# A change to a kernel

A Trainium2 kernel in raw Bass. Each change is traced through the code before it is run; then its result is given, and at the end why.

## The inputs

From the reference program:

~~~python
D_MODEL = 2048
BATCH = 1
SEQ = 256
DEPTH = 1
N_META = 16
SSM_WIDTH = D_MODEL // 2
SSM_GROUP = 16
SSM_GROUPS = SSM_WIDTH // SSM_GROUP
SSM_STATE = 64
DT_MIN = 1e-3
DT_MAX = 1e-1
HEAD_DIM = 128
N_HEADS = (D_MODEL // 2) // HEAD_DIM
N_KV_HEADS = 2
ATTN_WIDTH = N_HEADS * HEAD_DIM
KV_WIDTH = N_KV_HEADS * HEAD_DIM
WINDOW = 128
BLOCK = 128
N_BRANCH = 2
IN_COLS = SSM_WIDTH + ATTN_WIDTH + 2 * KV_WIDTH + N_BRANCH * D_MODEL
PEER_HEADS = 8
PEER_KEYS = 128
PEER_N_EXPERTS = PEER_KEYS * PEER_KEYS
PEER_QDIM = 256
PEER_TOPK = 16
PEER_TOKEN_BLOCK = 256
NORM_EPS = 1e-6
NEG_INF = -1e30
kernel_name = "hybrid_s5_swa_peer_encoder"
_drawn_inputs = setup_inputs
def setup_inputs(seed: int = 0) -> dict:
    key = jax.random.key(seed)
    ks = jax.random.split(key, 28)
    f32 = jnp.float32
    def nrm(k, shape, scale):
        return jax.random.normal(k, shape, f32) * scale
    G, P, C = SSM_GROUPS, SSM_STATE, SSM_GROUP
    n = jnp.arange(P, dtype=f32)
    return {
        "x": nrm(ks[0], (BATCH, SEQ, D_MODEL), 1.0),
        "meta_tokens": nrm(ks[1], (N_META, D_MODEL), 1.0),
        "norm_mix": 1.0 + nrm(ks[2], (DEPTH, D_MODEL), 0.05),
        "w_in": nrm(ks[3], (DEPTH, D_MODEL, IN_COLS), D_MODEL ** -0.5),
        "b_gate": nrm(ks[4], (DEPTH, N_BRANCH * D_MODEL), 0.02),
        "ssm_lam_re": -0.5 + nrm(ks[5], (DEPTH, 2, G, P), 0.01),
        "ssm_lam_im": math.pi * n + nrm(ks[6], (DEPTH, 2, G, P), 0.01),
        "ssm_log_dt": jax.random.uniform(ks[7], (DEPTH, 2, G), f32, math.log(DT_MIN), math.log(DT_MAX)),
        "ssm_b_re": nrm(ks[8], (DEPTH, 2, G, P, C), (2.0 * C) ** -0.5),
        "ssm_b_im": nrm(ks[9], (DEPTH, 2, G, P, C), (2.0 * C) ** -0.5),
        "ssm_c_re": nrm(ks[10], (DEPTH, 2, G, C, P), 0.5),
        "ssm_c_im": nrm(ks[11], (DEPTH, 2, G, C, P), 0.5),
        "ssm_d": nrm(ks[12], (DEPTH, SSM_WIDTH), 1.0),
        "ssm_w_glu": nrm(ks[13], (DEPTH, SSM_WIDTH, SSM_WIDTH), SSM_WIDTH ** -0.5),
        "ssm_b_glu": nrm(ks[14], (DEPTH, SSM_WIDTH), 0.02),
        "attn_sink": nrm(ks[15], (DEPTH, N_HEADS), 1.0),
        "w_proj_ssm": nrm(ks[16], (DEPTH, SSM_WIDTH, D_MODEL), SSM_WIDTH ** -0.5),
        "w_proj_attn": nrm(ks[17], (DEPTH, ATTN_WIDTH, D_MODEL), ATTN_WIDTH ** -0.5),
        "w_out": nrm(ks[18], (DEPTH, D_MODEL, D_MODEL), D_MODEL ** -0.5),
        "norm_ffn": 1.0 + nrm(ks[19], (DEPTH, D_MODEL), 0.05),
        "peer_w_q": nrm(ks[20], (DEPTH, D_MODEL, PEER_HEADS * PEER_QDIM), D_MODEL ** -0.5),
        "peer_k1": nrm(ks[21], (DEPTH, PEER_HEADS, PEER_KEYS, PEER_QDIM // 2), (PEER_QDIM // 2) ** -0.5),
        "peer_k2": nrm(ks[22], (DEPTH, PEER_HEADS, PEER_KEYS, PEER_QDIM // 2), (PEER_QDIM // 2) ** -0.5),
        "peer_u": nrm(ks[23], (DEPTH, PEER_N_EXPERTS, D_MODEL), D_MODEL ** -0.5),
        "peer_v": nrm(ks[24], (DEPTH, PEER_N_EXPERTS, D_MODEL), 0.5),
        "norm_final": 1.0 + nrm(ks[25], (D_MODEL,), 0.05),
    }
def setup_inputs(seed=0):
    import zlib
    import numpy as np
    out = dict(_drawn_inputs(seed))
    spreads = {}
    factors = {'b_gate': 5.237, 'ssm_lam_re': 6.799, 'ssm_b_glu': 5.101, 'attn_sink': 5.299}
    for name, (base, spread) in spreads.items():
        noise = np.random.default_rng([zlib.crc32(name.encode()), seed]).standard_normal(out[name].shape)
        drawn = base * np.exp(spread * noise) if base else spread * noise
        out[name] = __import__('jax').numpy.asarray(drawn.astype(out[name].dtype))
    for name, factor in factors.items():
        out[name] = (out[name] * factor).astype(out[name].dtype)
    return out
~~~

## The kernel

This version passes the check below. Parts that the changes do not touch are left out, as marked.

~~~python
from contextlib import ExitStack
import concourse.bass as bass
from concourse import mybir
import numpy as np
F32 = mybir.dt.float32
F32R = mybir.dt.float32r
U32 = mybir.dt.uint32
ALU = mybir.AluOpType
ACT = mybir.ActivationFunctionType
AX_X = mybir.AxisListType.X
P = 128
D = 2048
KT = D // P
META, SEQ = 16, 256
L = META + SEQ
TT = SEQ // P
SSM_W, GROUPS, GC, ST = 1024, 64, 16, 64
CT = SSM_W // P
NST = 2 * GROUPS * ST // P
SPC = NST // CT
HEADS, KVH, HD = 8, 2, 128
WINDOW = 128
GATES = 2 * D // P
PH, NK, TOPK = 8, 128, 16
EPS = 1e-6
RING = 4
# ... lines 27 to 30 left out
UV = 4
W_UK, W_V, W_Q, W_GATE, W_GLU, W_PROJ, W_OUT, W_PQ, W_END = 0, 10, 12, 20, 52, 56, 72, 88, 104
COLS, _at = {}, 0
# ... lines 34 to 36 left out
    COLS[_name] = (_at, _at + _n)
    _at += _n
NPAR = _at
# ... lines 40 to 42 left out
KEPT = SEQ // 2 + 1
WHOLE = 6
EARLY = 2
TO_ML = 1212
TURN = 3
# ... lines 48 to 53 stand in the diff
    with top:
        def sem(name):
            return top.enter_context(nc.semaphore(name))
        def sbt(stack, name, shape, dt=F32):
            return stack.enter_context(nc.sbuf_tensor(name, shape, dt))
        def over(*tensors):
            with ExitStack() as its:
                got = [sbt(its, name, shape, F32R) for name, shape in tensors]
            return got
        prm = sbt(top, "prm", [P, NPAR])
# ... lines 64 to 66 left out
        ring = sbt(top, "ring", [P, RING, D])
        hLx, = over(("hLx", [P, KT, SEQ]))
        xn = sbt(top, "xn", [P, TT, D])
        wh1, = over(("wh1", [P, 2, D]))
        ybH, yaH = over(("ybH", [P, HEADS, SEQ]), ("yaH", [P, CT, SEQ]))
        hs2 = sbt(top, "hs2", [P, TT, D])
        st = sbt(top, "st", [P, 16])
# ... lines 74 to 84 left out
        _, wh3 = over(("to_wh3", [P, 6 * D - (KT * L + 10 * L + KVH * HD + (HEADS + CT) * SEQ)]), ("wh3", [P, 2, D]))
# ... lines 86 to 143 left out
        exp_ = ExitStack()
        uv = sbt(exp_, "uv", [P, UV, 2, D])
        h2T = sbt(exp_, "h2T", [P, KT, SEQ])
        keyt = sbt(exp_, "keyt", [P, PH, 2, NK])
        gfin_q = sbt(exp_, "gfin_q", [P, 512])
        eid = sbt(exp_, "eid", [P, PAIRS, 2 * TOPK], U32)
        eidT = sbt(exp_, "eidT", [P, PAIRS, 2 * TOPK], U32)
        gw = sbt(exp_, "gw", [P, PAIRS, 2 * TOPK])
        sums = sbt(exp_, "sums", [P, 4, 32])
        av = sbt(exp_, "av", [P, 2, 2 * TOPK])
        ga = sbt(exp_, "ga", [P, 2, 2 * TOPK])
# ... lines 155 to 161 stand in the diff
        kr = sbt(exp_, "kr", [P, 2 * NK])
        tv = sbt(exp_, "tv", [P, 3, TOPK])
        ti = sbt(exp_, "ti", [P, 3, TOPK], U32)
        tif = sbt(exp_, "tif", [P, 4, TOPK])
        tq = sbt(exp_, "tq", [P, 2, TOPK], U32)
# ... lines 167 to 178 stand in the diff
        def col(name, a=0, b=None):
            lo, hi = COLS[name]
            return prm[:, lo + a:hi if b is None else lo + b]
# ... lines 182 to 187 stand in the diff
            return low_ring[:, n % RING, :].rearrange("p (m c) -> p m c", m=m, c=c)
        def high_slot(n):
            return (wh1 if n < W_GATE else wh2 if n < W_OUT or n % 4 < 2 else wh3)[:, n % 2, :]
# ... lines 191 to 199 left out
        s_x = [sem(f"s_x{t}") for t in range(TT + 1)]
        s_w = [sem(f"s_w{i}") for i in range(RING)]
        s_wdone = sem("s_wdone")
# ... lines 203 to 253 left out
        s_qp = sem("s_qp")
        s_ps, s_psc = sem("s_ps"), sem("s_psc")
        s_tk, s_gm, s_gex, s_eid = sem("s_tk"), sem("s_gm"), sem("s_gex"), sem("s_eid")
        s_u = [sem(f"s_u{i}") for i in range(UV)]
        s_vv = [sem(f"s_vv{i}") for i in range(UV)]
        s_dot = sem("s_dot")
        s_gl = sem("s_gl")
        s_eT, s_wp, s_wT, s_z, s_zero = sem("s_eT"), sem("s_wp"), sem("s_wT"), sem("s_z"), sem("s_zero")
        s_ex = sem("s_ex")
# ... lines 263 to 268 stand in the diff
        FIRST_MINUS = (((2, 0), (2, 1)), ((3, 0), (3, 1)), ((4, 0),), ((4, 1),), ((5, 0),), ((5, 1),), (), ((6, 0), (6, 1)))
        FIRST_OUT = ((0,), (1,), (2,), (), (3,), (), (4,), ())
        PPL = SPC
# ... lines 272 to 274 left out
        CHOSEN = [(0, 0)] + [c for g in range(PH // 2) for c in ((0, 2 * g + 1), (1, 2 * g), (1, 2 * g + 1), (0, 2 * g + 2)) if c[1] < PH]
        def chosen(T, h):
            return CHOSEN.index((T, h))
        def chosen_in(g):
# ... lines 279 to 284 stand in the diff
            return (b, t - k) if t >= k else (b - 1, t - k + PPL)
        def place(t):
            return t // PPC, t % 2, t % PPC // 2
        def units(t):
            cc, way, jp = place(t)
            return slice(4 * jp + way, 4 * jp + way + 3, 2)
        def after(b, t):
            return (b, 1) if t < PPC else (b + 1, 0)
        flat_ring = ring[:, :, :].rearrange("p r d -> p (r d)")
        def whole(T):
            at = (0, 2 * D - WHOLE * P, 4 * D - 2 * WHOLE * P, 4 * D - WHOLE * P)[T % RING]
# ... lines 296 to 306 left out
        def _(sp):
# ... lines 308 to 341 left out
            for n in range(W_OUT + 8, W_PQ):
# ... lines 343 to 347 left out
                if n == W_OUT + 10:
                    sp.dma_start(uv[:, 2, 1, :], W[W_PQ + 1, :, :]).then_inc(s_pq, 16)
                if n == W_OUT + 12:
                    sp.dma_start(gffn_b, gffn).then_inc(s_gbd, 16)
                if n == W_OUT + 13:
                    sp.dma_start(keyt[:, :, :, :].rearrange("p h s n -> p (h s n)"), keys).then_inc(s_key, 16)
                if n == W_OUT + 14:
                    for q in range(4):
                        sp.dma_start(gfin_q[32 * q:32 * q + 32, :], gfin[32 * q:32 * q + 32, 512 * q:512 * (q + 1)]).then_inc(s_gfd, 16)
            sp.wait_ge(s_front, 1)
            sp.dma_start(w_third, W[W_PQ + 2, :, :].rearrange("p (k c) -> p k c", c=P)).then_inc(s_third, 16)
            for s in range(RING):
                sp.wait_ge(s_wdone, W_PQ + s + 1)
                sp.dma_start(ring[:, s, :], W[W_PQ + 3 + s, :, :]).then_inc(s_w[s], 16)
            with sp.Fori(0, 2) as i:
                for s in range(RING):
                    sp.wait_ge(s_wdone, W_PQ + 8 + s + RING * i)
                    sp.dma_start(ring[:, s, :], W[bass.ds(W_PQ + 7 + s + RING * i, 1), :, :].rearrange("a p n -> (a p) n")
# ... lines 366 to 371 stand in the diff
                    sp.wait_ge(s_fin, 4 * t + 2 * half + 2)
                    for n in range(4):
                        at = slice(1024 * half, 1024 * (half + 1))
                        sp.dma_start(rows_out[t, n, :, 2 * half:2 * half + 2, :],
                                     xn[32 * n:32 * n + 32, t, at].rearrange("p (j i) -> p j i", j=2)).then_inc(s_out, 16)
            sp.wait_ge(s_out, 8 * 16 * TT)
        @block.gpsimd
        def _(pool):
            pool.sem_inc(s_msum, 2)
            pool.wait_ge(s_high, 1)
            pool.tensor_tensor(low_ring[:, 0, :], ring[:, 0, :], high_slot(0), ALU.subtract).then_inc(s_first, 1)
            pool.wait_ge(s_hL, 4 + KT)
            pool.wait_ge(s_xs, TT)
            pool.wait_ge(s_sq, 3)
            pool.tensor_tensor(hX, hH[:, KT - WHOLE:KT, META:L], hL[:, KT - WHOLE:KT, META:L], ALU.add).then_inc(s_hf, 1)
# ... lines 387 to 406 left out
            with pool.Fori(0, KT // 4) as i:
                for q in range(4):
                    pool.wait_ge(s_pm, 3 + q + 4 * i)
                    pool.tensor_tensor(fresh[:, q, :], gated[:, q % 2, 0, :], gated[:, q % 2, 1, :], ALU.add).then_inc(s_msum, 1)
                    pool.wait_ge(s_mh, 1 + q + 4 * i)
                    pool.tensor_tensor(flat(mL[:, bass.ds(q + 4 * i, 1), :]), fresh[:, q, :],
                                       flat(mH[:, bass.ds(q + 4 * i, 1), :]), ALU.subtract).then_inc(s_mT, 1)
            pool.wait_ge(s_wdone, RING + W_PQ)
            def input_rows_of(p, i):
                T, h, j = p // 4, 2 * (p % 4) + i // TOPK, i % TOPK
                m = PICKS * p + i
                if j == 0:
                    pool.wait_ge(s_eid, chosen(T, h) + 1)
                if p == 0 and i == 1:
                    pool.wait_ge(s_rows, TT)
                if p == 0 and i == 2:
# ... lines 423 to 436 stand in the diff
                        input_rows_of(p, i)
                    if p:
                        output_rows_of(p - 1, i)
                    if p == 0 and i == 8:
                        pool.wait_ge(s_wdone, RING + W_PQ + 3)
                        pool.memset(zd[:, :, :], 0.0).then_inc(s_zero, 1)
        @block.scalar
        def _(act):
# ... lines 445 to 451 left out
            act.sem_inc(s_qp, 2)
# ... lines 453 to 482 left out
            for m in range(W_V):
# ... lines 484 to 489 left out
                if m < CT:
                    for j in range(4):
                        for q in range(2):
                            at = 64 * (j % 2) + 32 * q
# ... lines 494 to 664 left out
            def square(T):
                act.wait_ge(s_hs, 4 + 7 + T)
                spare = sct[:, PH:2 * PH, :].rearrange("p h n -> p (h n)") if T else uv[:, 1, 1, :]
# ... lines 668 to 679 left out
            def peer_query(q, pair):
                act.wait_ge(s_wdone, RING + W_PQ + 1 + q + 4 * pair)
                nc.scalar.activation(qp[:, q % 2, :], ps[:, 4 + q % 2, 0:SEQ], ACT.Copy).then_inc(s_qp, 1)
            def peer_scores(hh, pair):
                act.wait_ge(s_ps, hh + 2 * pair + 1)
                act.wait_ge(s_nf, 2)
                for T in range(TT):
                    ins = nc.scalar.activation(flat(sct[:, bass.ds(T * PH + hh + 2 * pair, 1), :]),
                                               ps[:, 6 + hh, T * 2 * NK:(T + 1) * 2 * NK], ACT.Copy, scale=st[:, 2 + T:3 + T])
                ins.then_inc(s_psc, 1)
            def gate_exp(k):
                T, h = CHOSEN[k]
                act.wait_ge(s_gm, k + 1)
                nc.scalar.activation(gw[:, pair_of(T, h), TOPK * (h % 2):TOPK * (h % 2 + 1)], tv[:, 2, :], ACT.Exp, bias=gsum[:, 0:1],
                                     accum_out=gsum[:, 1:2]).then_inc(s_gex, 1)
            for q in range(2):
                act.wait_ge(s_fp, q + 1)
                nc.scalar.activation(qp[:, q, 0:P], ps[:, 2 + q, 0:P], ACT.Copy).then_inc(s_fq, 1)
            act.wait_ge(s_fp, 3)
            act.wait_ge(s_nf, 1)
            nc.scalar.activation(sct0[:, :], ps[:, 0, 0:2 * NK], ACT.Copy, scale=st[:, 2:3]).then_inc(s_fq, 1)
# ... lines 701 to 703 left out
            for q in range(2):
                act.wait_ge(s_wdone, RING + W_PQ + 1 + q)
                nc.scalar.activation(qp[:, q, P:SEQ], ps[:, 2 + q, P:SEQ], ACT.Copy).then_inc(s_qp, 1)
            root(1)
            act.wait_ge(s_ps, 1)
            act.wait_ge(s_nf, 2)
            nc.scalar.activation(sct[:, PH, :], ps[:, 6, 2 * NK:4 * NK], ACT.Copy, scale=st[:, 3:4]).then_inc(s_psc, 1)
# ... lines 711 to 758 stand in the diff
        def _(dve):
            dve.sem_inc(s_cpl, 16)
            dve.sem_inc(s_kbs, 2)
# ... lines 762 to 769 left out
            dve.sem_inc(s_dot, UV)
# ... lines 771 to 1149 left out
            def select(n, src=None):
# ... lines 1151 to 1153 left out
                def tl(ins):
                    k[0] += 1
                    ins.then_inc(s_tk, 1)
                    dve.wait_ge(s_tk, n * TK + k[0])
# ... lines 1158 to 1166 left out
                def cols_(ap):
                    return ap.rearrange("p (o a) -> p o a", o=1).broadcast_to([P, TOPK, TOPK])
                yield tl(nc.vector.tensor_tensor(cand[:, :, :], rows_(tv[:, 0, :]), cols_(tv[:, 1, :]), ALU.add))
                cf, of = cand[:, :, :].rearrange("p a b -> p (a b)"), oh[:, :, :].rearrange("p a b -> p (a b)")
                for ins in top16(tv[:, 2, :], ti[:, 2, :], cf, of):
                    yield tl(ins)
                nc.vector.tensor_scalar(gsum[:, 0:1], tv[:, 2, 0:1], -1.0, None, ALU.mult).then_inc(s_gm, 1)
                yield tl(nc.vector.tensor_scalar(tq[:, 0, :], ti[:, 2, :], 4, None, ALU.logical_shift_right))
                yield tl(nc.vector.tensor_scalar(tq[:, 1, :], ti[:, 2, :], TOPK - 1, None, ALU.bitwise_and))
                for s in range(2):
# ... lines 1177 to 1185 stand in the diff
                yield tl(nc.vector.tensor_scalar(gw[:, pair_of(T, h), at], gw[:, pair_of(T, h), at], gsum[:, 2:3], None, ALU.mult))
                assert k[0] == TK, k[0]
                if h % 2:
                    dve.wait_ge(s_eid, n + 1)
# ... lines 1190 to 1198 stand in the diff
                    dve.wait_ge(s_zero, 1)
                if p >= 2:
                    dve.wait_ge(s_ex, UV + PICKS * (p - 1))
                for b in range(4):
                    rows_ = slice(32 * b, 32 * b + 32)
                    ins = nc.vector.tensor_copy(zd[rows_, s, :].rearrange("p (s x) -> p s x", x=129)[:, :, 8 * b:8 * b + 97:32],
# ... lines 1205 to 1219 stand in the diff
                pass
            dve.wait_ge(s_wdone, RING + W_PQ)
            with_x(3, 1)
# ... lines 1223 to 1250 stand in the diff
            pe.sem_inc(s_wdone, RING)
            pe.sem_inc(s_bu, PPL)
            pe.sem_inc(s_y, PPL)
            pe.sem_inc(s_ex, UV)
            pe.sem_inc(s_gh, 2)
            pe.sem_inc(s_kb, 2)
            def weights_in(n0, i=0):
                pe.wait_ge(s_w[n0 % RING], 16 * (nth_load(n0) + 1) + 16 * i)
# ... lines 1259 to 1523 left out
            def last_out(c, k, T):
                n = W_OUT + 4 * c + k // 4
                wh, wl = whigh(n, 4, 512), wlow(n, 4, 512)
                dst, at = ps[:, 2 * ((c + 1) % 2) + T, :], slice(T * P, (T + 1) * P)
# ... lines 1528 to 1578 left out
            for half in range(2):
                pe.wait_ge(s_fq, half + 1)
                ins = nc.tensor.matmul(ps[:, 0, half * NK:(half + 1) * NK], qp[:, half, 0:P], keyt[:, 0, half, :],
                                       start=True, stop=True)
            ins.then_inc(s_fp, 1)
# ... lines 1584 to 1591 stand in the diff
            pe.wait_ge(s_fq, 3)
            residual(0, 0)
            pe.wait_ge(s_h2T, 4 + KT + 4)
            for q in range(2):
                head0(1, q, range(12, KT)).then_inc(s_wdone, 1)
            residual(0, 1)
            def peer_query(q, pair, part):
                third = (q, pair) == (2, 0)
                if part == 0:
                    if third:
                        pe.wait_ge(s_third, 16)
                    else:
                        weights_in(W_PQ + q - 3, pair)
                    pe.wait_ge(s_qp, 1 + q + 4 * pair)
                w = w_third if third else wtile(W_PQ + q - 3, KT, P)
                for k in range(8 * part, 8 * part + 8):
                    ins = nc.tensor.matmul(ps[:, 4 + q % 2, 0:SEQ], w[:, k, :], h2T[:, k, :], start=(k == 0), stop=(k == KT - 1))
                if part:
                    ins.then_inc(s_wdone, 1)
            def peer_scores(q, pair):
                hh, half = q // 2, q % 2
                pe.wait_ge(s_key, 16)
                pe.wait_ge(s_qp, 3 + q + 4 * pair)
                if half == 0:
                    pe.wait_ge(s_psc, 1 + hh + 2 * pair)
                for T in range(TT):
                    ins = nc.tensor.matmul(ps[:, 6 + hh, T * 2 * NK + half * NK:T * 2 * NK + (half + 1) * NK],
                                           qp[:, half, T * P:(T + 1) * P],
                                           keyt[:, bass.ds(2 * pair + hh, 1), half, :].rearrange("p a n -> p (a n)"),
                                           start=True, stop=True)
                if half:
                    ins.then_inc(s_ps, 1)
            for half in range(2):
                pe.wait_ge(s_qp, 3 + half)
                ins = nc.tensor.matmul(ps[:, 6, (2 + half) * NK:(3 + half) * NK], qp[:, half, P:SEQ], keyt[:, 0, half, :],
                                       start=True, stop=True)
            ins.then_inc(s_ps, 1)
            for n in range(2, 4):
                residual(0, n)
            for part in range(2):
                peer_query(2, 0, part)
            def picked(p, r):
# ... lines 1634 to 1668 stand in the diff
    f = lambda n: np.asarray(a[n], np.float32) if np.asarray(a[n]).dtype != np.float32 else np.asarray(a[n])
    w_in = f("w_in")[0]
    def tiles(w):
        k, n = w.shape
        return w.reshape(k // P, P, n // P, P).transpose(2, 1, 0, 3).reshape(n // P, P, k)
    def rows(w, c):
        k, n = w.shape
        m = D // c
        return w.reshape(k // P // m, m, P, n // c, c).transpose(3, 0, 2, 1, 4).reshape(-1, P, D)
# ... lines 1678 to 1692 left out
    alibi = np.concatenate([np.zeros((SEQ, META), np.float32), bias], 1).reshape(TT, P, L).transpose(1, 0, 2).reshape(P, TT * L)
# ... lines 1694 to 1698 left out
        np.broadcast_to(np.arange(L, dtype=np.float32), (P, L)), np.eye(P, dtype=np.float32), alibi,
        np.broadcast_to(np.arange(TOPK, dtype=np.float32), (P, TOPK)), column(f("norm_ffn")[0], KT)], axis=1)
# ... lines 1701 to 1725 left out
~~~

## The check

Each version is built for the chip and then run in the instruction-level simulator with its race detector on. The run must end, and the outputs must be finite and agree with the reference within bounds. A version can fail by a data race, a semaphore race, a deadlock, NaN or inf, wrong values, a read of memory that it has not written, or a refusal by the build. The simulator fills memory that was never written with NaN and refuses most reads of bytes that still belong to an earlier tile. The race detector takes semaphore waits and drains, with what follows from them, as order. Queue order serves between TensorE's matmuls and transposes, except in the row-tile case below; on another engine it does not order a compute instruction's write after an earlier compute instruction's read, whatever the distance. It also counts as data races, when nothing orders them, two engines on one PSUM bank and 32-partition quadrant, reads included; two matmuls from different row tiles of one tiling mode into one bank and quadrant; and two Pool instructions in which different Q7 cores both read or both write the same 16 partitions, the cores being counted from each operand's start partition. A wait on an engine's compute instruction covers its earlier compute instructions. Most reads of SBUF or PSUM bytes last written under another tensor's name are refused, padding included.

## Change 1, to the kernel above

~~~diff
--- before.py
+++ after.py
@@ -48,6 +48,9 @@
 PAIRS = TT * PH // 2
 PICKS = 2 * TOPK
 ZW = 8 * 129
+XT = 32
+E0 = NK - XT
+SEG = 8
 PART = (KT - WHOLE) // 2
 def build(nc, W, keys, par, bw, cw, meta, x, gffn, gfin, u_tab, v_tab, out):
     top = ExitStack()
@@ -155,7 +158,10 @@
         wp = sbt(exp_, "wp", [P, 2, 2 * TOPK])
         wT = sbt(exp_, "wT", [P, 2, 32])
         fin = sbt(exp_, "fin", [P, TT, 16])
-        sbt(exp_, "to_sct0", [P, 352])
+        e2f = sbt(exp_, "e2f", [P, TT, PH * TOPK])
+        kept = sbt(exp_, "kept", [P, 2 * TOPK], U32)
+        wm = sbt(exp_, "wm", [P, 2 * TOPK])
+        sbt(exp_, "to_sct0", [P, 32])
         sct0 = sbt(exp_, "sct0", [P, 2 * NK])
         qp = sbt(exp_, "qp", [P, 2, SEQ])
         ks = sbt(exp_, "ks", [P, 2 * NK])
@@ -167,12 +173,26 @@
         cand = sbt(exp_, "cand", [P, TOPK, TOPK])
         oh = sbt(exp_, "oh", [P, TOPK, TOPK])
         gsum = sbt(exp_, "gsum", [P, 4])
-        sbt(exp_, "to_over_mL", [P, 384])
-        over_mL = sbt(exp_, "over_mL", [P, KT, SEQ])
+        e1f = sbt(exp_, "e1f", [P, TT, PH * TOPK])
+        sbt(exp_, "to_late", [P, 128])
+        late = sbt(exp_, "late", [P, 2 * ZW + SEG * SEQ])
+        over_mL = late[:, 0:KT * SEQ].rearrange("p (k t) -> p k t", k=KT)
         w_third = over_mL[:, :, 0:P]
-        zd = over_mL[:, :, :].rearrange("p k t -> p (k t)")[:, 0:2 * ZW].rearrange("p (s z) -> p s z", s=2)
+        zd = late[:, 0:2 * ZW].rearrange("p (s z) -> p s z", s=2)
         sct = sbt(exp_, "sct", [P, TT * PH, 2 * NK])
         exp_.close()
+        acts = [late[:, 2 * ZW:2 * ZW + SEG * SEQ].rearrange("p (i t) -> p i t", i=SEG),
+                hs2[:, 0, :].rearrange("p (i t) -> p i t", i=SEG),
+                keyt[:, :, :, :].rearrange("p h s n -> p h (s n)"),
+                sct[:, 0:PH, :]]
+        def act_tile(i):
+            return acts[i // SEG][:, i % SEG, :]
+        h2flat = h2T[:, :, :].rearrange("p k t -> p (k t)")
+        oh2 = h2flat[:, 0:2 * 8 * NK].rearrange("p (s t n) -> p s t n", s=2, t=8)
+        half0 = h2flat[:, D:2 * D]
+        sct1 = sct[:, PH:2 * PH, :].rearrange("p h n -> p (h n)")
+        eTs = sct1[:, 0:TT * 3 * P].rearrange("p (t k n) -> p t k n", t=TT, k=3)
+        oh1 = sct1[:, TT * 3 * P:TT * 3 * P + 2 * 8 * XT].rearrange("p (s t n) -> p s t n", s=2, t=8)
         gffn_b = uv[:, 1, 0, :]
         w_head0 = uv[:, 2, :, :].rearrange("p q (m c) -> p q m c", c=P)
         ps = top.enter_context(nc.psum_tensor("ps", [P, 8, 512], F32))
@@ -182,6 +202,8 @@
         ident = col("ident")
         iota = col("iota")
         alibi = col("alibi").rearrange("p (b t) -> p b t", b=TT)
+        scales, roots_on = col("alibi", 0, SEQ), col("alibi", SEQ, 2 * SEQ).rearrange("p (t n) -> p t n", t=TT)
+        ones = prm[:, COLS["lam_re"][0]:COLS["lam_re"][0] + P]
         def wtile(n, m, c):
             return ring[:, n % RING, :].rearrange("p (m c) -> p m c", m=m, c=c)
         def wlow(n, m, c):
@@ -263,6 +285,8 @@
         s_sums, s_tot = sem("s_sums"), sem("s_tot")
         s_fsq, s_frt, s_fin, s_out = (sem(n) for n in ("s_fsq", "s_frt", "s_fin", "s_out"))
         s_fcp = sem("s_fcp")
+        s_dt, s_du, s_dm, s_da, s_ar, s_ag = (sem(n) for n in ("s_dt", "s_du", "s_dm", "s_da", "s_ar", "s_ag"))
+        s_oh, s_g, s_aw, s_dvd, s_qe = (sem(n) for n in ("s_oh", "s_g", "s_aw", "s_dvd", "s_qe"))
         LAG = 2
         PICKS_FROM = 4
         FIRST_HALVES = ((), ((2, 0), (2, 1)), ((3, 0),), ((3, 1),), ((4, 0),), ((4, 1),), ((5, 0),), ((5, 1),))
@@ -279,6 +303,23 @@
             return range(1 + 4 * g, min(5 + 4 * g, len(CHOSEN)))
         def pair_of(T, h):
             return T * (PH // 2) + h // 2
+        PQ_LOADS = (16, 15, 15, 15)
+        def dense_load(k):
+            return PQ_LOADS[k % 2] + k // 2 + 1 if k < XT else PQ_LOADS[k % RING] + (XT // 2 if k % RING < 2 else 0) + (k - XT) // RING + 1
+        ROUNDS = 4 * (XT + 1)
+        EARLY_ROUNDS = 8
+        PACK = PICKS + ROUNDS - EARLY_ROUNDS
+        def rounds_at(at):
+            return range(at - PICKS + EARLY_ROUNDS, min(at - PICKS + EARLY_ROUNDS + 1, ROUNDS)) if at >= PICKS else range(0)
+        def chunk_at(c):
+            return PACK + 1 + 4 * c // 3
+        def halves_by(at):
+            return max(0, min(64, 3 * (at - PACK - 1) // 2))
+        DENSE_V = PACK + 2 + 44
+        def quarter_at(n):
+            return DENSE_V + 16 * (n + 1)
+        def bank_at(b):
+            return PACK + 5 + 2 * (4 * b + 3) // 3
         block = top.enter_context(nc.Block())
         BODIES = CT // 2
         def behind(b, t, k):
@@ -366,6 +407,21 @@
                                  ).then_inc(s_w[s], 16)
             sp.wait_ge(s_wdone, W_PQ + 16)
             sp.dma_start(ring[:, 0, :], W[W_PQ + 15, :, :]).then_inc(s_w[0], 16)
+            for i in range(XT):
+                if i < 2:
+                    sp.wait_ge(s_wdone, RING + W_PQ + 16)
+                else:
+                    sp.wait_ge(s_dt, 4 * (i - 2) + 4)
+                sp.dma_start(ring[:, i % 2, :], u_tab[(E0 + i) * NK:(E0 + i + 1) * NK, :]).then_inc(s_w[i % 2], 16)
+            for k in range(XT):
+                n, m = k // SEG, k % SEG
+                if k < RING:
+                    sp.wait_ge(s_dm, 4 * XT)
+                else:
+                    sp.wait_ge(s_dvd, k - RING + 1)
+                rows4 = slice((E0 + 4 * m) * NK, (E0 + 4 * m + 4) * NK)
+                sp.dma_start(ring[:, k % RING, :].rearrange("p (i c) -> p i c", i=4),
+                             v_tab[rows4, 512 * n:512 * (n + 1)].rearrange("(i p) c -> p i c", p=P)).then_inc(s_w[k % RING], 16)
             rows_out = out.rearrange("(t c j) (n i) -> t n c j i", t=TT, j=4, n=4)
             for t in range(TT):
                 for half in range(2):
@@ -423,14 +479,17 @@
                     pool.wait_ge(s_wdone, RING + W_PQ + 2)
                 pool.wait_ge(s_dot, m + 1)
                 pool.indirect_dma_start(uv[:, m % UV, 0, :], None, u_tab,
-                                        bass.IndirectOffsetOnAxis(ap=eid[:, p, i:i + 1], axis=0)).then_inc(s_u[m % UV], 16)
+                                        bass.IndirectOffsetOnAxis(ap=eid[:, p, i:i + 1], axis=0),
+                                        bounds_check=E0 * NK - 1, oob_is_err=False).then_inc(s_u[m % UV], 16)
             def output_rows_of(p, r):
                 m = PICKS * p + r
                 if r == 0:
                     pool.wait_ge(s_eT, p + 1)
                 pool.wait_ge(s_ex, m + 1)
+                last = (E0 if m >= UV else NK) * NK - 1
                 pool.indirect_dma_start(uv[:, m % UV, 1, :], None, v_tab,
-                                        bass.IndirectOffsetOnAxis(ap=eidT[:, p, r:r + 1], axis=0)).then_inc(s_vv[m % UV], 16)
+                                        bass.IndirectOffsetOnAxis(ap=eidT[:, p, r:r + 1], axis=0),
+                                        bounds_check=last, oob_is_err=False).then_inc(s_vv[m % UV], 16)
             for p in range(PAIRS + 1):
                 for i in range(PICKS):
                     if p < PAIRS:
@@ -711,48 +770,103 @@
             def gelus(p, hh):
                 act.wait_ge(s_dot, UV + PICKS * p + TOPK * (hh + 1))
                 if p >= 2:
-                    act.wait_ge(s_wp, p - 1)
+                    act.wait_ge(s_wp, 4 * (p - 1))
                 at = slice(TOPK * hh, TOPK * (hh + 1))
                 nc.scalar.activation(ga[:, p % 2, at], av[:, p % 2, at], ACT.Gelu_apprx_tanh, scale=st[:, 2 + p // 4:3 + p // 4]
                                      ).then_inc(s_gl, 1)
+            def half_kept(at):
+                for j in range(4):
+                    if at:
+                        act.wait_ge(s_tot, j + 2)
+                    else:
+                        act.wait_ge(s_ex, UV + PICKS * 4)
+                    nc.scalar.activation(half0[:, 512 * j:512 * (j + 1)], ps[:, at + j, :], ACT.Copy).then_inc(s_fcp, 1)
             def squares_of(T):
-                if T == 0:
-                    act.wait_ge(s_ex, UV + PICKS * 4)
-                    for j in range(4):
-                        nc.scalar.activation(hs2[:, 0, 512 * j:512 * (j + 1)], ps[:, j, :], ACT.Copy).then_inc(s_fcp, 1)
-                else:
+                if T:
                     nc.scalar.activation(st[:, 14:15], st[:, 9:10], ACT.Sqrt)
-                spare = hs2 if T else xn
                 for j in range(4):
                     if T:
                         act.wait_ge(s_ex, UV + PICKS * PAIRS - 3 + j)
-                    nc.scalar.activation(spare[:, T, 512 * j:512 * (j + 1)], ps[:, 4 * T + j, :], ACT.Square,
-                                         accum_out=fin[:, T, j:j + 1]).then_inc(s_fsq, 1)
+                    nc.scalar.activation(hs2[:, 1, 512 * j:512 * (j + 1)] if T else xn[:, 0, 512 * j:512 * (j + 1)], ps[:, (0 if T else 4) + j, :],
+                                         ACT.Square, accum_out=fin[:, T, j:j + 1]).then_inc(s_fsq, 1)
+            def turned_rows(n):
+                i, c = n // 4, n % 4
+                if i < XT:
+                    act.wait_ge(s_dt, n + 1)
+                    if i >= 2:
+                        act.wait_ge(s_dm, 4 * (i - 2) + c + 1)
+                    nc.scalar.activation(ring[:, 2 + i % 2, 512 * c:512 * (c + 1)], ps[:, 4 + n % 2, :], ACT.Copy).then_inc(s_du, 1)
+                if i and c == 3:
+                    act.wait_ge(s_dm, 4 * i)
+                    if i - 1 >= 3 * SEG:
+                        act.wait_ge(s_tk, (chosen(0, PH - 1) + 1) * 31)
+                    nc.scalar.activation(act_tile(i - 1), ps[:, 6 + (i - 1) % 2, 0:SEQ], ACT.Copy).then_inc(s_da, 1)
+            def act_gelu(k):
+                act.wait_ge(s_ar, k + 1)
+                nc.scalar.activation(acts[k], acts[k], ACT.Gelu_apprx_tanh).then_inc(s_ag, 1)
             def roots_of(T):
                 act.wait_ge(s_frt, T + 1)
                 nc.scalar.activation(fin[:, T, 8:12], fin[:, T, 4:8], ACT.Sqrt).then_inc(s_fsq, 1)
             peer_query(2, 0)
             peer_query(3, 0)
             peer_scores(1, 0)
-            for p in range(PAIRS):
+            act.wait_ge(s_tot, 1)
+            nc.scalar.activation(scales, ps[:, 4, SEQ:2 * SEQ], ACT.Copy).then_inc(s_ag, 1)
+            peer_query(0, 1)
+            peer_query(1, 1)
+            gate_exp(1)
+            peer_query(2, 1)
+            peer_scores(0, 1)
+            peer_query(3, 1)
+            peer_query(0, 2)
+            peer_scores(1, 1)
+            gate_exp(2)
+            peer_query(1, 2)
+            gelus(0, 0)
+            peer_query(2, 2)
+            peer_scores(0, 2)
+            peer_query(3, 2)
+            gate_exp(3)
+            peer_query(0, 3)
+            peer_scores(1, 2)
+            peer_query(1, 3)
+            peer_query(2, 3)
+            peer_scores(0, 3)
+            gate_exp(4)
+            peer_query(3, 3)
+            peer_scores(1, 3)
+            for n in range(EARLY_ROUNDS):
+                turned_rows(n)
+            for p in range(1, PAIRS + 1):
                 exps = list(chosen_in(p)) if p < PH // 2 else []
                 for i in range(PICKS):
-                    if p and i == 1:
+                    at = PICKS * p + i
+                    if i == 0:
                         gelus(p - 1, 1)
+                        if p == PAIRS // 2 + 1:
+                            half_kept(0)
+                    for n in rounds_at(at):
+                        turned_rows(n)
+                        if n % (4 * SEG) == 8 and n > 4 * SEG:
+                            act_gelu(n // (4 * SEG) - 1)
                     if i % 8 == 5 and i // 8 < len(exps):
                         gate_exp(exps[i // 8])
-                    if i == TOPK + 1:
+                    if i == TOPK + 1 and p < PAIRS:
                         gelus(p, 0)
-                    if p < PH // 2 - 1:
-                        if i in (5, 9, 13, 17):
-                            peer_query((i - 5) // 4, p + 1)
-                        if i in (12, 20):
-                            peer_scores((i - 12) // 8, p + 1)
-                    if p == PAIRS // 2 + 1 and i == 3:
+                    if at == PACK:
+                        for T in range(TT):
+                            act.wait_ge(s_dt, 4 * XT + T + 1)
+                            nc.scalar.activation(eTs[:, T], ps[:, 4 + T, 0:3 * P].rearrange("p (k n) -> p k n", k=3), ACT.Copy).then_inc(s_du, 1)
+                        act_gelu(XT // SEG - 1)
+                    for n in range(4):
+                        if at == quarter_at(n):
+                            act.wait_ge(s_dvd, SEG * (n + 1))
+                            nc.scalar.activation(xn[:, 0, 512 * n:512 * (n + 1)], ps[:, 4 + 2 * (n % 2), :], ACT.Copy).then_inc(s_qe, 1)
+                    if at == quarter_at(3) + 3:
+                        half_kept(4)
                         squares_of(0)
-                    if p == PAIRS // 2 + 1 and i == 8:
+                    if p == PAIRS and i == PICKS - 4:
                         roots_of(0)
-            gelus(PAIRS - 1, 1)
             squares_of(1)
             roots_of(1)
         @block.vector
@@ -1177,9 +1291,10 @@
                     yield tl(nc.vector.tensor_copy(tif[:, 2 + s, :], tq[:, s, :]))
                     yield tl(nc.vector.tensor_tensor(oh[:, :, :], rows_(tif[:, 2 + s, :]), cols_(col("iota16")), ALU.is_equal))
                     yield tl(nc.vector.tensor_tensor(oh[:, :, :], oh[:, :, :], cols_(tif[:, s, :]), ALU.mult))
-                    yield tl(nc.vector.tensor_reduce(tif[:, 2 + s, :], oh[:, :, :], AX_X, ALU.add))
+                    yield tl(nc.vector.tensor_reduce((e1f, e2f)[s][:, T, TOPK * h:TOPK * (h + 1)], oh[:, :, :], AX_X, ALU.add))
                 at = slice(TOPK * (h % 2), TOPK * (h % 2 + 1))
-                nc.vector.scalar_tensor_tensor(eid[:, pair_of(T, h), at], tif[:, 2, :], float(NK), tif[:, 3, :], ALU.mult, ALU.add
+                nc.vector.scalar_tensor_tensor(eid[:, pair_of(T, h), at], e1f[:, T, TOPK * h:TOPK * (h + 1)], float(NK),
+                                               e2f[:, T, TOPK * h:TOPK * (h + 1)], ALU.mult, ALU.add
                                                ).then_inc(s_eid, 1)
                 dve.wait_ge(s_gex, n + 1)
                 yield tl(nc.vector.reciprocal(gsum[:, 2:3], gsum[:, 1:2]))
@@ -1190,9 +1305,13 @@
                     nc.vector.transpose(eidT[:, pair_of(T, h), :], eid[:, pair_of(T, h), :]).then_inc(s_eT, 1)
             def weights(p):
                 s = p % 2
+                nc.vector.tensor_scalar(kept[:, :], eid[:, p, :], float(E0 * NK), None, ALU.is_lt).then_inc(s_wp, 1)
+                nc.vector.memset(wp[:, s, :], 0.0).then_inc(s_wp, 1)
                 dve.wait_ge(s_gl, 2 * p + 2)
-                nc.vector.tensor_tensor(wp[:, s, :], ga[:, s, :], gw[:, p, :], ALU.mult).then_inc(s_wp, 1)
-                dve.wait_ge(s_wp, p + 1)
+                nc.vector.tensor_tensor(wm[:, :], ga[:, s, :], gw[:, p, :], ALU.mult).then_inc(s_wp, 1)
+                dve.wait_ge(s_wp, 4 * p + 3)
+                nc.vector.copy_predicated(wp[:, s, :], kept[:, :], wm[:, :]).then_inc(s_wp, 1)
+                dve.wait_ge(s_wp, 4 * p + 4)
                 nc.vector.transpose(wT[:, s, :], wp[:, s, :]).then_inc(s_wT, 1)
                 dve.wait_ge(s_wT, p + 1)
                 if p == 0:
@@ -1205,15 +1324,15 @@
                                                 wT[rows_, s, :].rearrange("p (s j) -> p s j", j=4))
                 ins.then_inc(s_z, 1)
             def final(T):
-                dve.wait_ge(s_tot, T + 1)
-                nc.vector.tensor_scalar(fin[:, T, 4:8], ps[:, 0, 0:4], 1.0 / D, EPS, ALU.mult, ALU.add).then_inc(s_frt, 1)
+                dve.wait_ge(s_tot, T + 6)
+                nc.vector.tensor_scalar(fin[:, T, 4:8], ps[:, 4 + T, 0:4], 1.0 / D, EPS, ALU.mult, ALU.add).then_inc(s_frt, 1)
                 dve.wait_ge(s_frt, T + 1)
                 dve.wait_ge(s_fsq, 5 * T + 5)
                 rstd(fin[:, T, 12:16], fin[:, T, 0:4], fin[:, T, 4:8], fin[:, T, 8:12])
                 dve.wait_ge(s_gfd, 64)
                 for j in range(4):
                     at = slice(512 * j, 512 * (j + 1))
-                    nc.vector.scalar_tensor_tensor(xn[:, T, at], ps[:, 4 + j, :] if T else hs2[:, 0, at], fin[:, T, 12 + j:13 + j], gfin_q[:, :],
+                    nc.vector.scalar_tensor_tensor(xn[:, T, at], ps[:, j, :] if T else half0[:, at], fin[:, T, 12 + j:13 + j], gfin_q[:, :],
                                                    ALU.mult, ALU.mult).then_inc(s_fin, 1)
             dve.wait_ge(s_fq, 3)
             for _ in select(0, sct0[:, :]):
@@ -1223,28 +1342,74 @@
             rows(1)
             mean_square(1)
             factor(1)
+            def act_scaled(k):
+                dve.wait_ge(s_ag, 1)
+                dve.wait_ge(s_da, SEG * (k + 1))
+                nc.vector.tensor_tensor(acts[k], acts[k], scales.rearrange("p (o t) -> p o t", o=1).broadcast_to([P, SEG, SEQ]), ALU.mult
+                                        ).then_inc(s_ar, 1)
+            def one_hots(c):
+                T, t0 = c // 16, 8 * (c % 16)
+                def over_keys(k, n):
+                    return eTs[:, T, k, t0:t0 + 8].rearrange("p (t o) -> p t o", o=1).broadcast_to([P, 8, n])
+                dve.wait_ge(s_du, 4 * XT + T + 1)
+                if c == 0:
+                    dve.wait_ge(s_dm, 4 * XT)
+                if c >= 2:
+                    dve.wait_ge(s_g, 2 * (c - 2) + 2)
+                nc.vector.tensor_tensor(oh1[:, c % 2], iota[:, E0:NK].rearrange("p (o n) -> p o n", o=1).broadcast_to([P, 8, XT]),
+                                        over_keys(0, XT), ALU.is_equal).then_inc(s_oh, 1)
+                nc.vector.tensor_tensor(oh2[:, c % 2], iota[:, 0:NK].rearrange("p (o n) -> p o n", o=1).broadcast_to([P, 8, NK]),
+                                        over_keys(1, NK), ALU.is_equal).then_inc(s_oh, 1)
+                dve.wait_ge(s_oh, 3 * c + 1)
+                nc.vector.tensor_tensor(oh1[:, c % 2], oh1[:, c % 2], over_keys(2, XT), ALU.mult).then_inc(s_oh, 1)
+            def act_weighted(b):
+                dve.wait_ge(s_g, 4 * (b + 1))
+                dve.wait_ge(s_ag, 1 + XT // SEG)
+                got = ps[:, 6 + b % 2, :].rearrange("p (t i) -> p i t", i=XT)
+                for k in range(XT // SEG):
+                    to = acts[k][:, :, 16 * b:16 * b + 16]
+                    ins = nc.vector.tensor_tensor(to, to, got[:, SEG * k:SEG * (k + 1), :], ALU.mult)
+                ins.then_inc(s_aw, 1)
             dve.wait_ge(s_rows, TT)
             for q in range(4):
                 nc.vector.tensor_copy(sums[32 * q:32 * q + 32, :, :], ident[32 * q:32 * q + 32, 32 * q:32 * q + 32].rearrange(
                     "p (o c) -> p o c", o=1).broadcast_to([32, 4, 32])).then_inc(s_sums, 1)
-            for p in range(PAIRS):
+            nc.vector.memset(ones, 1.0).then_inc(s_sums, 1)
+            for T in range(TT):
+                nc.vector.tensor_scalar(roots_on[:, T, :], ident, st[:, 2 + T:3 + T], None, ALU.mult).then_inc(s_sums, 1)
+            for p in range(PAIRS + 1):
                 T = p // 4
                 picks = (ins for n in (chosen_in(p) if T == 0 else ()) for ins in select(n))
                 for i in range(PICKS):
                     m = PICKS * p + i
-                    dve.wait_ge(s_u[m % UV], 16 * (m // UV + 1))
-                    nc.vector.tensor_tensor_reduce(uv[:, m % UV, 0, :], uv[:, m % UV, 0, :], xn[:, T, :], 1.0, 0.0,
-                                                   ALU.mult, ALU.add, av[:, p % 2, i:i + 1]).then_inc(s_dot, 1)
-                    if p and i == 1:
+                    if p < PAIRS:
+                        dve.wait_ge(s_u[m % UV], 16 * (m // UV + 1))
+                        nc.vector.tensor_tensor_reduce(uv[:, m % UV, 0, :], uv[:, m % UV, 0, :], xn[:, T, :], 1.0, 0.0,
+                                                       ALU.mult, ALU.add, av[:, p % 2, i:i + 1]).then_inc(s_dot, 1)
+                    if p and i == 0:
                         weights(p - 1)
                     if p or i >= PICKS_FROM:
                         for _ in range(4 if p else 5):
                             next(picks, None)
-                    if p == PAIRS // 2 + 1 and i == 8:
-                        final(0)
+                    for n in rounds_at(m):
+                        if n % (4 * SEG) == 6 and n > 4 * SEG:
+                            act_scaled(n // (4 * SEG) - 1)
+                    if m == PACK:
+                        act_scaled(XT // SEG - 1)
+                    for c in range(32):
+                        if chunk_at(c) == m:
+                            one_hots(c)
+                    for b in range(16):
+                        if bank_at(b) == m:
+                            act_weighted(b)
+                    for n in range(4):
+                        if quarter_at(n) + 1 == m:
+                            dve.wait_ge(s_dvd, SEG * (n + 1))
+                            at = slice(512 * n, 512 * (n + 1))
+                            nc.vector.tensor_tensor(hs2[:, 1, at], hs2[:, 1, at], ps[:, 5 + 2 * (n % 2), :], ALU.add).then_inc(s_qe, 1)
                 for _ in picks:
                     pass
-            weights(PAIRS - 1)
+            final(0)
             final(1)
         @block.tensor
         def _(pe):
@@ -1584,8 +1749,8 @@
             second(range(1, KT))
             def residual(T, j):
                 for n in range(4):
-                    nc.tensor.matmul(ps[32 * n:32 * n + 32, 4 * T + j, :], ident[:, j::4], hs2[:, T, n * 512:(n + 1) * 512],
-                                     start=True, stop=False, skip_group_check=True)
+                    nc.tensor.matmul(ps[32 * n:32 * n + 32, j, :], ident[:, j::4], hs2[:, T, n * 512:(n + 1) * 512],
+                                     start=(T == 0), stop=False, skip_group_check=True)
             for q in range(2):
                 head0(1, q, range(12))
             last_transposes(1)
@@ -1634,35 +1799,128 @@
                 m, T, j = PICKS * p + r, p // 4, r % 4
                 if r == 0:
                     pe.wait_ge(s_z, p + 1)
+                if p == 4 and r < 4:
+                    pe.wait_ge(s_fcp, r + 1)
                 pe.wait_ge(s_vv[m % UV], 16 * (m // UV + 1))
-                last = p % 4 == 3 and r >= PICKS - 4
                 for n in range(4):
-                    ins = nc.tensor.matmul(ps[32 * n:32 * n + 32, 4 * T + j, :], zd[:, p % 2, 32 * r:32 * r + 32],
-                                           uv[:, m % UV, 1, n * 512:(n + 1) * 512], start=False, stop=last, skip_group_check=True)
+                    ins = nc.tensor.matmul(ps[32 * n:32 * n + 32, j, :], zd[:, p % 2, 32 * r:32 * r + 32],
+                                           uv[:, m % UV, 1, n * 512:(n + 1) * 512], start=(p == 4 and r < 4),
+                                           stop=(p % 4 == 3 and r >= PICKS - 4), skip_group_check=True)
                 ins.then_inc(s_ex, 1)
             def totals(T):
                 pe.wait_ge(s_sums, 4)
                 pe.wait_ge(s_fsq, 5 * T + 4)
-                nc.tensor.matmul(ps[:, 0, 0:4], sums[:, :, :].rearrange("p n c -> p (n c)"), fin[:, T, 0:4], start=True, stop=True
+                nc.tensor.matmul(ps[:, 4 + T, 0:4], sums[:, :, :].rearrange("p n c -> p (n c)"), fin[:, T, 0:4], start=True, stop=True
                                  ).then_inc(s_tot, 1)
+            def dense_inputs():
+                for n in range(ROUNDS):
+                    i, c = n // 4, n % 4
+                    if i < XT:
+                        if c == 0:
+                            pe.wait_ge(s_w[i % 2], 16 * dense_load(i))
+                        if n >= 2:
+                            pe.wait_ge(s_du, n - 1)
+                        for k in range(4 * c, 4 * c + 4):
+                            ins = nc.tensor.transpose(ps[:, 4 + n % 2, k % 4 * P:(k % 4 + 1) * P], ring[:, i % 2, k * P:(k + 1) * P], ident)
+                        ins.then_inc(s_dt, 1)
+                    if i:
+                        pe.wait_ge(s_du, 4 * (i - 1) + c + 1)
+                        if c == 0 and i >= 3:
+                            pe.wait_ge(s_da, i - 2)
+                        for k in range(4 * c, 4 * c + 4):
+                            ins = nc.tensor.matmul(ps[:, 6 + (i - 1) % 2, 0:SEQ], ring[:, 2 + (i - 1) % 2, k * P:(k + 1) * P], h2T[:, k, :],
+                                                   start=(k == 0), stop=(k == KT - 1))
+                        ins.then_inc(s_dm, 1)
+                    yield
+            def picks_turned():
+                pe.wait_ge(s_tk, 31 * len(CHOSEN))
+                pe.wait_ge(s_du, 4 * XT)
+                for T in range(TT):
+                    for k, of in enumerate((e1f[:, T, :], e2f[:, T, :], gw[:, 4 * T:4 * T + 4, :].rearrange("p g k -> p (g k)"))):
+                        ins = nc.tensor.transpose(ps[:, 4 + T, k * P:(k + 1) * P], of, ident)
+                    ins.then_inc(s_dt, 1)
+            def gates_spread():
+                for h in range(64):
+                    b, c = h // 4, h // 2
+                    if h == 0:
+                        pe.wait_ge(s_da, XT)
+                    if h % 4 == 0 and b >= 2:
+                        pe.wait_ge(s_aw, b - 1)
+                    if h % 2 == 0:
+                        pe.wait_ge(s_oh, 3 * c + 3)
+                    for t in range(4 * (h % 2), 4 * (h % 2) + 4):
+                        at = XT * (8 * (c % 2) + t)
+                        ins = nc.tensor.matmul(ps[:, 6 + b % 2, at:at + XT], oh2[:, c % 2, t, :], oh1[:, c % 2, t, :], start=True, stop=True,
+                                               skip_group_check=True)
+                    ins.then_inc(s_g, 1)
+                    yield
+            def dense_outputs():
+                pe.wait_ge(s_aw, 16)
+                for n in range(4):
+                    if n == 0:
+                        pe.wait_ge(s_du, 4 * XT + 2)
+                    elif n >= 2:
+                        pe.wait_ge(s_qe, 2 * (n - 1))
+                    for m in range(SEG):
+                        k = SEG * n + m
+                        pe.wait_ge(s_w[k % RING], 16 * dense_load(XT + k))
+                        v4 = ring[:, k % RING, :].rearrange("p (i c) -> p i c", i=4)
+                        for i in range(4):
+                            for T in range(TT):
+                                ins = nc.tensor.matmul(ps[:, 4 + 2 * (n % 2) + T, :], act_tile(4 * m + i)[:, T * P:(T + 1) * P], v4[:, i, :],
+                                                       start=(m == 0 and i == 0), stop=(m == SEG - 1 and i == 3))
+                            if i == 1:
+                                yield
+                        ins.then_inc(s_dvd, 1)
+                        yield
+            def assembled():
+                for j in range(4):
+                    pe.wait_ge(s_qe, 8)
+                    for n in range(4):
+                        nc.tensor.matmul(ps[32 * n:32 * n + 32, 4 + j, :], ident[:, j::4], xn[:, 0, n * 512:(n + 1) * 512],
+                                         start=True, stop=False, skip_group_check=True)
+                    nc.tensor.matmul(ps[:, 4 + j, :], ident, half0[:, 512 * j:512 * (j + 1)], start=False, stop=True, skip_group_check=True
+                                     ).then_inc(s_tot, 1)
             peer_scores(2, 0)
             peer_query(3, 0, 0)
             peer_query(3, 0, 1)
+            pe.wait_ge(s_sums, 7)
+            pe.wait_ge(s_qp, 3 + 2)
+            nc.tensor.matmul(ps[:, 4, SEQ:2 * SEQ], ones, roots_on[:, :, :].rearrange("p t n -> p (t n)"), start=True, stop=True).then_inc(s_tot, 1)
             peer_scores(3, 0)
-            for p in range(PAIRS + 1):
-                if p == PAIRS // 2:
-                    pe.wait_ge(s_psc, 2 + PH)
-                    for j in range(4):
-                        residual(1, j)
+            pe.wait_ge(s_ag, 1)
+            for g in range(1, PH // 2):
+                for q in range(4):
+                    for part in range(2):
+                        peer_query(q, g, part)
+                    if q == 0 and g > 1:
+                        peer_scores(3, g - 1)
+                    if q:
+                        peer_scores(q - 1, g)
+            peer_scores(3, PH // 2 - 1)
+            pe.wait_ge(s_qp, 2 + 16)
+            pe.wait_ge(s_psc, 2 + PH)
+            inputs, spread, outputs = dense_inputs(), gates_spread(), dense_outputs()
+            for n in range(EARLY_ROUNDS):
+                next(inputs)
+            for p in range(1, PAIRS + 1):
                 for i in range(PICKS):
-                    if p:
-                        picked(p - 1, i)
-                    if p < PH // 2 - 1:
-                        if i % 2 and i < 16:
-                            peer_query(i // 4, p + 1, i // 2 % 2)
-                        if i in (6, 10, 14, 18):
-                            peer_scores((i - 6) // 4, p + 1)
-                    if p == PAIRS // 2 + 1 and i == 6:
+                    at = PICKS * p + i
+                    picked(p - 1, i)
+                    for n in rounds_at(at):
+                        next(inputs)
+                    if at == PACK:
+                        picks_turned()
+                    for _ in range(halves_by(at) - halves_by(at - 1)):
+                        next(spread)
+                    if at >= DENSE_V:
+                        next(outputs, None)
+                    if at == quarter_at(3) + 2:
+                        assembled()
+                    if at == quarter_at(3) + 5:
+                        for j in range(4):
+                            residual(1, j)
+                    if p == PAIRS and i == PICKS - 5:
                         totals(0)
             totals(1)
 def lay_out(a):
~~~

### Trace

1. The diff, in order:
- Constants: XT=32, E0=96, SEG=8. Experts from 96·128 up move to a dense path.
- SBUF: `e2f`, `kept`, `wm`, `e1f`, `late`, and views `acts`, `oh1`, `oh2`, `half0`, `eTs` over `late`, `hs2`, `keyt`, `sct`, `h2T`. `scales`, `roots_on` and `ones` lie in `prm`.
- Eleven semaphores, among them `s_qe`, and the schedule functions.
- sync: `u_tab` and `v_tab` loads into `ring`.
- Pool: `bounds_check` on both gathers.
- ACT: `half_kept`, `turned_rows`, `act_gelu`, the quarter copies, peer queries hoisted.
- DVE: predicated `weights`, `act_scaled`, `one_hots`, `act_weighted`, the quarter adds, `final` renumbered.
- PE: both halves accumulate in banks 0..3; the dense path uses banks 4..7.

2. Space. The first pad goes 352 = 256+32+32+32, exact. The second goes 384 = 256+128. `late` is 2·1032+2048 = 4112 against 4096, so 64 bytes are added per partition. The total cannot be formed from the printed lines; the growth is small.

3. Schedule numbers. ROUNDS = 4·33 = 132 and PACK = 32+132-8 = 156. DENSE_V = 202. `quarter_at` gives 218, 234, 250, 266. Chunks run from 157 to 198. `bank_at(15)` = 161+42 = 203.

4. Does hoisting the peer queries deadlock? DVE select 2 needs `gate_exp(2)`, which ACT issues before `gelus(0, 0)`. That gelu needs dots up to m=15. By then DVE has issued 11·5 = 55 steps, inside select 2. Select 3 needs `gate_exp(3)`, issued after that gelu. PE reaches pair 3 without any picks. No cycle.

5. Bank 4 for `scales`: PE waits `s_qp` ≥ 5, which is 2 initial plus three copies, so ACT has read `peer_query(2, 0)`. The next write of bank 4 follows `s_ag` ≥ 1. Closed. `roots_on` reads `st[:, 3:4]` after `factor(1)`, whose body is left out; `final` uses the output of the same `rstd` with no local wait, which suggests that the wait is inside it.

6. Dense input rounds. Round 0 waits `s_w[0]` ≥ 16·17, from 16 earlier loads plus one. Round n waits `s_du` ≥ n-1 for bank 4+n%2. Round 4i+c reads ring slot 2+(i-1)%2 after `s_du` ≥ 4(i-1)+c+1; ACT overwrites it after `s_dm`. For i=31, tile 30 goes into `sct` after `s_tk` ≥ 14·31, since `chosen(0, 7)` is 13. These orders hold. TK is not printed.

7. `half_kept(0)` sits at 160 and waits for `s_ex` of pick 127. PE issued its last `h2T` read at 155, before that pick, so `half0` is free. `picked(4, r)` waits `s_fcp` ≥ r+1 before it restarts banks 0..3. `residual(1, j)` then adds to them with start False. Closed.

8. `weights`: the memset of `wp`, the mask and the product precede `dve.wait_ge(s_wp, 4 * p + 3)`; the copy is followed by a wait of 4p+4. ACT's `s_wp` ≥ 4(p-1) covers buffer reuse. Closed.

9. What does a skipped gather row leave behind? Input rows use bound 12287 even for m<UV, whereas output rows take the full bound for the first four. On a partition where the first pick is out of range, `uv[:, 0, 0, :]` is read without a gather write. The dot is dropped by `copy_predicated`, so even NaN does not reach `wp`. No printed line writes `uv[:, 0, 0, :]` earlier; lines are left out. This is a real risk of a refused read, and it depends on whether skipped rows count as written.

10. `s_qe` is incremented by two engines. ACT: `ps[:, 4 + 2 * (n % 2), :]` ... `then_inc(s_qe, 1)` at 218, 234, 250, 266. DVE: `ps[:, 5 + 2 * (n % 2), :]` ... `then_inc(s_qe, 1)` at 219, 235, 251, 267. PE before group n≥2: `pe.wait_ge(s_qe, 2 * (n - 1))`. Can the wrong two meet it?

11. Group 2, threshold 2, guards banks 4 and 5. Could ACT 0 and ACT 1 meet it? Between them ACT runs `gelus(6, 1)` at 224, waiting for dots through m=223, which covers DVE's add at 219. Could DVE 0 and DVE 1 meet it? `weights(6)` at DVE position 224 waits `s_gl` ≥ 14, issued by ACT after its copy at 218. Both substitutions are closed.

12. Group 3, threshold 4, guards banks 6 and 7. The wanted increments are ACT 0, DVE 0, ACT 1, DVE 1. ACT 2 at 250 follows `gelus(7, 0)` at 241, which waits for dots through 239 and so covers DVE 1 at 235. DVE 2 at 251 waits only `s_dvd` ≥ 24. That count is reached by PE's group 2, which needed only ACT 0 and DVE 0. The next DVE wait on ACT is in `weights(7)` at 256, after 251.

13. Does another path put ACT 1 before DVE 2? DVE's dots wait on `s_u`, Pool's gathers on `s_dot`, `s_ex`, `s_eT` and, at each head's first pick, `s_eid`, and PE's picks here on `s_z` and `s_vv`. `s_aw` and `s_ag` are finished by about 203. None depends on ACT at 234. So ACT 0, DVE 0, DVE 1, DVE 2 may make 4 while ACT has yet to copy bank 6. DVE 2 is not ordered after PE's wait for 4 either, because its own wait is met by `s_dvd` 24, issued before that wait.

14. The consequence: PE's group 3 may start writing bank 6 while ACT 1 reads it. The Trainium skill's PSUM page says that engines on one bank and quadrant at once collide, and the guard belongs on the bank. The count does not identify ACT's copy.

15. The end. `assembled` waits `s_qe` ≥ 8, all increments. `s_tot` goes 1, 2..5, 6, 7, and `final` waits T+6. `half_kept(4)` waits for all four before `xn[:, 0]` is overwritten. `totals(1)` uses bank 5 after `s_fsq` 9. These close.

16. Weighing. The `s_qe` ≥ 4 wait can be met by different increments, which follows from printed lines alone. The stale first input rows come earlier but hang on how skipped rows are tracked. The forecast is a semaphore race on `s_qe`, with a refused read of `uv` as the alternative.

Verdict before the run: it fails with a semaphore race (chance of passing: 27 in 100).

### Result

The version failed with a semaphore race.

~~~text
SemaphoreRace: DVE (I-8855) increments semaphore 253:s_qe from 5 to 6 and is not ordered after PE (I-16214)'s wait for it >= 4, which can be met by Activation (I-4998) (incremented it to 3) and also by this update: on hardware the wait may pass after either.
~~~

## Trying a fix

Steps 12 to 14 found it. The message's 5 to 6 is DVE's third quarter add, the increment to 3 is ACT's second copy, and the PE wait >= 4 is group 3's. Each reader can have its own count; finished `s_aw`, incremented only by DVE, can carry the adds. `assembled` must follow.

~~~diff
--- before.py
+++ after.py
@@ -1407,5 +1407,5 @@
                             dve.wait_ge(s_dvd, SEG * (n + 1))
                             at = slice(512 * n, 512 * (n + 1))
-                            nc.vector.tensor_tensor(hs2[:, 1, at], hs2[:, 1, at], ps[:, 5 + 2 * (n % 2), :], ALU.add).then_inc(s_qe, 1)
+                            nc.vector.tensor_tensor(hs2[:, 1, at], hs2[:, 1, at], ps[:, 5 + 2 * (n % 2), :], ALU.add).then_inc(s_aw, 1)
                 for _ in picks:
                     pass
@@ -1861,5 +1861,6 @@
                         pe.wait_ge(s_du, 4 * XT + 2)
                     elif n >= 2:
-                        pe.wait_ge(s_qe, 2 * (n - 1))
+                        pe.wait_ge(s_qe, n - 1)
+                        pe.wait_ge(s_aw, 16 + n - 1)
                     for m in range(SEG):
                         k = SEG * n + m
@@ -1876,5 +1877,6 @@
             def assembled():
                 for j in range(4):
-                    pe.wait_ge(s_qe, 8)
+                    pe.wait_ge(s_qe, 4)
+                    pe.wait_ge(s_aw, 20)
                     for n in range(4):
                         nc.tensor.matmul(ps[32 * n:32 * n + 32, 4 + j, :], ident[:, j::4], xn[:, 0, n * 512:(n + 1) * 512],
~~~

`s_qe` now counts ACT's four copies and `s_aw` runs from 16 to 20 through DVE's adds, so both banks of a group are guarded and later increments follow the counted ones on their engine. `bank_at(15)` is 203, before the first add at 219, so the older `s_aw` waits keep their meaning. No semaphore or space is added. The risk is an end phase the first fault hid, from `assembled` to `final(1)`, or wrong values; its printed waits appear closed. Chance of passing: 83 in 100.

The patched version passed the check.

The run confirms that the race on `s_qe` is gone and that nothing behind it, from `assembled` to `final(1)`, fails the check; the patched version was not run on a chip. The patch cures the fault: PE now waits for ACT's copy and DVE's add by separate counts. It gives up no part of the change. The `assembled` hunk follows from the new counts, and no run tested it alone.

## Why change 1 failed

The rule behind the message holds for any wait for at least a count: an increment that the wait did not count is safe when it is ordered after the wait, or after the increments that the wait counted. DVE's add for n=2 had neither order, because ACT's copy for n=1 was among the counted ones and nothing put it before that add. Before the change there was no `s_qe` and no dense path to guard.

A chip could be harmed if ACT lags (not run): PE would write bank 6 before or during ACT's read. The Trainium skill's PSUM page says that such an overlap raises a collision and that colliding reads return wrong data.

The trace in hindsight. The forecast was right. Steps 12 and 13 decided it, and both hold: step 12 found the substitution, and step 13 the missing order, "met by `s_dvd` 24, issued before that wait". Step 5 leaned on a guess about the left-out `rstd` and `factor` bodies; step 9 leaned on left-out lines for `uv[:, 0, 0, :]`. The patched version keeps both bounded gathers and was not refused, which settles step 9's doubt for the checker only. It keeps the hoisted queries of step 4 too, and shows no deadlock.

To carry over. When a change lets two engines raise one semaphore and a third waits for an intermediate count, list each engine's later increments and check whether they can stand in for the other engine's missing one; here threshold 2 was safe and threshold 4 was not.
